# A change to a kernel

A Trainium2 kernel in Tile. Each change is traced through the code before it is run; then its result is given, and at the end why.

## The inputs

From the reference program:

~~~python
D_MODEL = 1024
BATCH = 1
SEQ = 1024
DEPTH = 1
CONV_WIDTH = D_MODEL
CONV_K = 3
HEAD_DIM = 64
N_Q_HEADS = 8
N_KV_HEADS = 2
GQA_GROUP = N_Q_HEADS // N_KV_HEADS
WINDOW = 128
BLOCK = WINDOW
ROPE_THETA = 10000.0
Q_WIDTH = N_Q_HEADS * HEAD_DIM
KV_WIDTH = N_KV_HEADS * HEAD_DIM
D_FF = 2816
FFN_CONV_K = 3
EPS = 1e-5
IN_SIZES = (CONV_WIDTH, CONV_WIDTH, CONV_WIDTH, Q_WIDTH, KV_WIDTH, KV_WIDTH, D_MODEL, D_MODEL)
IN_WIDTH = sum(IN_SIZES)
IN_SPLITS = tuple(int(c) for c in np.cumsum(IN_SIZES)[:-1])
kernel_name = "hybrid_shortconv_swa_sinks_convffn"
_drawn_inputs = setup_inputs
def setup_inputs(seed: int = 0) -> dict:
    key = jax.random.key(seed)
    ks = jax.random.split(key, 20)
    f32 = jnp.float32
    def nrm(k, shape, scale):
        return jax.random.normal(k, shape, f32) * scale
    x = jax.random.normal(ks[0], (BATCH, SEQ, D_MODEL), f32)
    positions = jnp.broadcast_to(jnp.arange(SEQ, dtype=jnp.int32), (BATCH, SEQ))
    return {
        "x": x,
        "positions": positions,
        "norm_mix_w": 1.0 + nrm(ks[1], (DEPTH, D_MODEL), 0.02),
        "w_in": nrm(ks[2], (DEPTH, D_MODEL, IN_WIDTH), D_MODEL ** -0.5),
        "b_in": nrm(ks[3], (DEPTH, IN_WIDTH), 0.02),
        "conv_mix_w": nrm(ks[4], (DEPTH, CONV_K, CONV_WIDTH), CONV_K ** -0.5),
        "w_conv_out": nrm(ks[5], (DEPTH, CONV_WIDTH, D_MODEL), CONV_WIDTH ** -0.5),
        "w_attn_out": nrm(ks[6], (DEPTH, Q_WIDTH, D_MODEL), Q_WIDTH ** -0.5),
        "b_attn_out": nrm(ks[7], (DEPTH, D_MODEL), 0.02),
        "sinks": nrm(ks[8], (DEPTH, N_Q_HEADS), 1.0),
        "w_mix_out": nrm(ks[9], (DEPTH, D_MODEL, D_MODEL), D_MODEL ** -0.5),
        "norm_ffn_w": 1.0 + nrm(ks[10], (DEPTH, D_MODEL), 0.02),
        "w_ffn_up": nrm(ks[11], (DEPTH, D_MODEL, 2 * D_FF), D_MODEL ** -0.5),
        "ffn_conv_w": nrm(ks[12], (DEPTH, FFN_CONV_K, D_FF), FFN_CONV_K ** -0.5),
        "ffn_conv_b": nrm(ks[13], (DEPTH, D_FF), 0.02),
        "w_ffn_down": nrm(ks[14], (DEPTH, D_FF, D_MODEL), D_FF ** -0.5),
        "norm_final_w": 1.0 + nrm(ks[15], (D_MODEL,), 0.02),
    }
def setup_inputs(seed=0):
    import zlib
    import numpy as np
    out = dict(_drawn_inputs(seed))
    spreads = {}
    factors = {'norm_mix_w': 2.783,
     'b_attn_out': 44.096,
     'sinks': 64.0,
     'norm_ffn_w': 12.652,
     'ffn_conv_b': 17.574,
     'norm_final_w': 8.172,
     'b_in': 3.464}
    for name, (base, spread) in spreads.items():
        noise = np.random.default_rng([zlib.crc32(name.encode()), seed]).standard_normal(out[name].shape)
        drawn = base * np.exp(spread * noise) if base else spread * noise
        out[name] = __import__('jax').numpy.asarray(drawn.astype(out[name].dtype))
    for name, factor in factors.items():
        out[name] = (out[name] * factor).astype(out[name].dtype)
    return out
~~~

## The kernel

This version passes the check below. Parts that the changes do not touch are left out, as marked.

~~~python
from contextlib import ExitStack
import numpy as np
import concourse.bass as bass
import concourse.tile as tile
from concourse import mybir
from concourse._compat import with_exitstack
F32 = mybir.dt.float32
F32R = mybir.dt.float32r
I32 = mybir.dt.int32
AF = mybir.ActivationFunctionType
ALU = mybir.AluOpType
P = 128
D = 1024
T = 1024
KC = D // P
NT = T // P
DFF = 2816
NF = DFF // P
NG = NF // 2
HD = 64
WIN = 128
EPS = 1e-5
N_ACT = 16
N_TMP = 2
N_WARM = (16, 2, 5)
SCALE = HD ** -0.5
MAGIC = 12582912.0
TWO_PI = 6.283185307179586
NEG = -3.0e38
COL_BIN = 0
COL_CW = COL_BIN + 46
COL_BAO = COL_CW + 24
COL_FW = COL_BAO + 8
COL_FB = COL_FW + 3 * NF
COL_SINK = COL_FB + NF
N_COL = COL_SINK + 8
CST_ID = 0
CST_FREQ = 128
CST_MASK = CST_FREQ + 32
N_CST = CST_MASK + 512
U_Q, U_K, U_V = 0, 4, 5
U_C, U_X, U_B = 6, 14, 22
U_GC, U_GA = 30, 38
def pieces_of_inv_two_pi(n):
    from fractions import Fraction
    rest = 1 / (2 * Fraction(314159265358979323846264338327950288419716939937510, 10 ** 50))
    out = []
    for _ in range(n):
        e = 0
        while rest * Fraction(2) ** e < 2 ** 11:
            e += 1
        k = int(rest * Fraction(2) ** e)
        out.append(float(Fraction(k) / Fraction(2) ** e))
        rest -= Fraction(k) / Fraction(2) ** e
    return out
@with_exitstack
def hybrid_kernel(ctx, tc, x, pos, cst, pcol, norms, w_in, w_ao, w_co, w_mix, w_up, w_down, out):
    nc = tc.nc
    const = ctx.enter_context(tc.tile_pool(name="const", bufs=1))
    small = ctx.enter_context(tc.tile_pool(name="small", bufs=3))
    actp = ctx.enter_context(tc.tile_pool(name="actp", bufs=N_ACT))
    tmpp = ctx.enter_context(tc.tile_pool(name="tmpp", bufs=N_TMP))
    rawp = ctx.enter_context(tc.tile_pool(name="rawp", bufs=2))
    dram = ctx.enter_context(tc.tile_pool(name="dram", bufs=1, space=bass.MemoryType.DRAM))
    psum = tc.alloc_tile_pool(name="psum", bufs=4, space=bass.MemoryType.PSUM)
    midp = tc.alloc_tile_pool(name="midp", bufs=2)
    wp = tc.alloc_tile_pool(name="wp", bufs=3)
    big = tc.alloc_tile_pool(name="big", bufs=1, side="right")
    def act(name, dt=F32, shape=(P, T)):
        return actp.tile(list(shape), dt, name=name, tag="act")
    def tmp(name, dt=F32, shape=(P, T)):
        return tmpp.tile(list(shape), dt, name=name, tag="tmp")
    def mid(name, dt=F32, shape=(P, 4, T)):
        return midp.tile(list(shape), dt, name=name, tag="mid")
    def ps(name, shape=(P, T)):
        return psum.tile(list(shape), F32, name=name, tag="mm")
    cst_sb = const.tile([P, N_CST], F32, name="cst_sb")
    pcol_sb = const.tile([P, N_COL], F32, name="pcol_sb")
    ident = cst_sb[:, CST_ID:CST_ID + P]
    masks = [cst_sb[:, CST_MASK + 256 * i:CST_MASK + 256 * (i + 1)] for i in range(2)]
    eps = const.tile([P, 1], F32, name="eps")
    def pc(i):
        return pcol_sb[:, i:i + 1]
    def norm_weights(i):
        wb = act(f"nw{i}")
        tc.keep_in_program_order(nc.scalar.dma_start(wb, norms[i:i + 1, :].broadcast_to([P, D])))
        return wb
    def load_unit(src, name):
        raw = rawp.tile([P, 1024], F32, name=f"raw_{name}", tag="raw")
        nc.sync.dma_start(raw, src)
        return raw
    def split_unit(raw, name, spare=False, eng=None):
        if spare:
            hi, lo = act(f"wh_{name}", F32R), act(f"wl_{name}", F32R)
        else:
            hl = wp.tile([P, 2, 1024], F32R, name=f"w_{name}", tag="w")
            hi, lo = hl[:, 0], hl[:, 1]
        split(raw, hi, lo, eng)
        return hi, lo
    def unit(src, name, spare=False):
        return split_unit(load_unit(src, name), name, spare)
    def split(src, hi, lo, eng=None):
        first = nc.scalar.copy(hi, src)
        (eng or nc.vector).tensor_sub(lo, src, hi.bitcast(F32))
        return first
    def mm3(dst, ah, al, bh, bl, first, last):
        nc.tensor.matmul(dst, ah, bh, start=first, stop=False)
        nc.tensor.matmul(dst, ah, bl, start=False, stop=False)
        nc.tensor.matmul(dst, al, bh, start=False, stop=last)
    def rstd_of(sums, name):
        st = small.tile([P, 6], F32, name=f"st_{name}", tag="st")
        if len(sums) > 1:
            nc.vector.tensor_add(st[:, 0:1], sums[0], sums[1])
            sums = [st[:, 0:1]]
        nc.scalar.activation(st[:, 2:3], sums[0], AF.Sqrt, bias=eps, scale=1.0 / D)
        nc.vector.tensor_scalar(st[:, 1:2], sums[0], 1.0 / D, EPS, op0=ALU.mult, op1=ALU.add)
        nc.vector.reciprocal(st[:, 3:4], st[:, 2:3])
        nc.vector.scalar_tensor_tensor(st[:, 4:5], st[:, 3:4], st[:, 1:2], st[:, 3:4], op0=ALU.mult, op1=ALU.mult)
        nc.vector.tensor_scalar(st[:, 4:5], st[:, 4:5], -0.5, 1.5, op0=ALU.mult, op1=ALU.add)
        nc.vector.tensor_mul(st[:, 5:6], st[:, 3:4], st[:, 4:5])
        return st[:, 5:6]
    def square_sum(xt, junk, name):
        ss = small.tile([P, 1], F32, name=f"ss_{name}", tag="ss", bufs=4)
        nc.scalar.activation(junk, xt, AF.Square, accum_out=ss)
        return ss
    def norm_rows(xt, wb, name):
        y = act(f"y_{name}")
        r = rstd_of([square_sum(xt, y, name)], name)
        nc.vector.scalar_tensor_tensor(y, xt, r, wb, op0=ALU.mult, op1=ALU.mult)
        return y
    turned = {}
    def norm_cols(y, u, t, name, step=None):
        if step is not True:
            tp = turned[name] = ps(f"tp_{name}", (P, KC, P))
            for kc in range(KC):
                nc.tensor.transpose(tp[:, kc], y[:, kc * P:(kc + 1) * P], ident)
        if step is not False:
            cols = slice(t * P, (t + 1) * P)
            split(turned[name], u[:, 0, :, cols], u[:, 1, :, cols])
    def gemm_part(acc, w, u, cols, kcs=range(KC)):
        for kc in kcs:
            f = slice(kc * P, (kc + 1) * P)
            mm3(acc[:, cols], w[0][:, f], w[1][:, f], u[:, 0, kc, cols], u[:, 1, kc, cols], kc == 0, kc == KC - 1)
    halves = [slice(h * 512, (h + 1) * 512) for h in range(2)]
    def gemm_feat(w, u, name):
        acc = ps(f"ps_{name}")
        for cols in halves:
            gemm_part(acc, w, u, cols)
        return acc
    def rope_angles():
# ... lines 151 to 155 left out
        a1r, ri, a2 = a1.bitcast(F32R), ri.bitcast(I32), ang
        yield v.tensor_copy(posf, posi)
        yield v.tensor_mul(ang, posf.unsqueeze(2).broadcast_to([P, NT, 32]),
                           cst_sb[:, CST_FREQ:CST_FREQ + 32].unsqueeze(1).broadcast_to([P, NT, 32]))
        yield v.tensor_copy(a1r, ang)
        yield v.tensor_sub(ang, ang, a1)
        yield v.tensor_scalar_mul(f, a1, c[0])
        yield v.tensor_copy(ri, f)
        yield v.tensor_copy(rr, ri)
        yield v.tensor_sub(acc, f, rr)
        v = nc.gpsimd
        for a, ci in ((a2, c[0]), (a1, c[1]), (a2, c[1]), (a1, c[2])):
            yield v.tensor_scalar_mul(f, a, ci)
            yield v.tensor_scalar_add(rr, f, MAGIC)
            yield v.tensor_scalar_sub(rr, rr, MAGIC)
            yield v.tensor_sub(f, f, rr)
            yield v.tensor_add(acc, acc, f)
        v = nc.vector
        for a, ci in ((a2, c[2]), (a1, c[3]), (a2, c[3]), (a1, c[4])):
            yield v.scalar_tensor_tensor(acc, a, ci, acc, op0=ALU.mult, op1=ALU.add)
        yield v.tensor_scalar_add(f, acc, MAGIC)
        yield v.tensor_scalar_sub(f, f, MAGIC)
        yield v.tensor_sub(ang, acc, f)
        yield v.tensor_scalar_add(acc, acc, 0.25)
        yield v.tensor_scalar_add(f, acc, MAGIC)
        yield v.tensor_scalar_sub(f, f, MAGIC)
        yield v.tensor_sub(rr, acc, f)
        for i in range(2):
            for dst, src, sign in ((cost, rr, 1), (sint, ang, 2 * i - 1)):
                nc.scalar.activation(dst[:, :, :, i], src.unsqueeze(2).broadcast_to([P, NT, 2, 32]), AF.Sin, scale=sign * TWO_PI)
        tables.extend([cost, sint])
    def turn_on(n=99):
        for _ in zip(range(n), angles):
            pass
    def rope_table(src, name):
        tp = ps(f"tp_{name}", (P, NT, P))
        for t in range(NT):
            nc.tensor.transpose(tp[:, t], src[:, t].rearrange("p a b f -> p (a b f)"), ident)
        dst = act(name)
        nc.scalar.copy(dst, tp.rearrange("p t q -> p (t q)"))
        return dst
    posi = const.tile([P, NT], I32, name="posi")
    warm = const.tile([P, 1], F32, name="warm")
    posf = const.tile([P, NT], F32, name="posf")
    u = big.tile([P, 2, KC, T], F32R, name="u1", tag="u")
    tables = []
    angles = rope_angles()
    xts, ys, early, ps_early = {}, {}, {}, {}
    zero = const.tile([P, 512], mybir.dt.bfloat16, name="zero")
    def keep_warm(n):
        z = ps("warm_up", (P, 512))
        for _ in range(n):
            nc.tensor.matmul(z, zero[:, :P], zero, start=True, stop=True)
    def load_x(t):
        xts[t] = act(f"x_{t}")
        nc.sync.dma_start(xts[t], x[t * P:(t + 1) * P, :])
    def rows_of(t):
        ys[t] = norm_rows(xts[t], wb, f"a{t}")
    def cols_of(t, step=None):
        norm_cols(ys[t], u, t, f"a{t}", step)
    def part(name, qt):
        if qt == 0:
            ps_early[name] = ps(f"ps_{name}")
        cols = slice(qt * 256, (qt + 1) * 256)
        for a, b in ((0, 0), (1, 0), (0, 1)):
            for kc in range(KC):
                f = slice(kc * P, (kc + 1) * P)
                nc.tensor.matmul(ps_early[name][:, cols], early[name][a][:, f], u[:, b, kc, cols],
                                 start=(a + b + kc) == 0, stop=b == 1 and kc == KC - 1)
    with tc.manual_schedule(engines={mybir.EngineType.PE, mybir.EngineType.Activation, mybir.EngineType.DVE, mybir.EngineType.SP, mybir.EngineType.Pool}):
        nc.vector.memset(eps, EPS)
        nc.scalar.activation(warm, eps, AF.Sqrt)
        nc.gpsimd.memset(zero, 0.0)
        keep_warm(N_WARM[0])
        load_x(0)
        nc.scalar.dma_start(posi, pos)
        nc.scalar.dma_start(cst_sb[:, CST_FREQ:CST_MASK], cst[:, CST_FREQ:CST_MASK])
        wb = act("nw0")
        nc.sync.dma_start(wb, norms[0:1, :].broadcast_to([P, D]))
        load_x(1)
        nc.sync.dma_start(cst_sb[:, :CST_FREQ], cst[:, :CST_FREQ])
# ... lines 237 to 246 left out
        keep_warm(N_WARM[1])
        cols_of(0, True)
        early["k"] = split_unit(raw_k, "k", eng=nc.gpsimd)
        turn_on(5)
        cols_of(1)
        keep_warm(N_WARM[2])
        raw_q1 = load_unit(w_in[U_Q + 1], "q1")
        load_x(5)
        load_x(6)
# ... lines 256 to 263 left out
        cols_of(2)
        early["q1"] = split_unit(raw_q1, "q1")
        rows_of(4)
        part("q0", 0)
# ... lines 268 to 291 left out
    def rope_load(acc, col, name):
        r, sw = act(f"r_{name}"), act(f"sw_{name}")
        nc.scalar.activation(r, acc, AF.Identity, bias=pc(col))
        for b in range(4):
            o = b ^ 1
            nc.gpsimd.dma_start(sw[b * 32:(b + 1) * 32], r[o * 32:(o + 1) * 32])
        return r, sw, name
    def rope(part):
        r, sw, name = part
        q = tmp(f"q_{name}")
        nc.vector.tensor_mul(q, r, cos)
        nc.vector.tensor_mul(sw, sw, sin)
        nc.vector.tensor_add(q, q, sw)
        return q
# ... lines 306 to 310 left out
    def rope_keys(part):
        k = rope(part)
        for g in range(2):
            split(k[own[g]], ks[g][own[g]], kl[own[g]])
        for g in range(2):
            nc.vector.tensor_copy(ks[g][other[g]], ks[g][own[g]].bitcast(F32))
    def rope_queries(part, c):
        q = rope(part)
        for g in range(2):
            split(q[own[g]], qs[g][own[g], c], qs[g][other[g], c])
# ... lines 321 to 334 left out
    nc.scalar.activation(vraw, pv, AF.Identity, bias=pc(COL_BIN + U_V))
# ... lines 336 to 338 left out
    w_fill, ps_fill = {}, {}
    def fill_split(f, raw):
        w_fill[f] = split_unit(raw, f"fill{f}")
    def fill_part(f, h, kcs):
        if h == 0 and kcs[0] == 0:
            ps_fill[f] = ps(f"ps_fill{f}")
        gemm_part(ps_fill[f], w_fill[f], u, halves[h], kcs)
    def fill_evict(f):
        col, alloc = fillers[f]
        filled[f] = alloc(f"fill{f}")
        return nc.scalar.activation(filled[f], ps_fill[f], AF.Identity, bias=pc(COL_BIN + col))
    class Step:
        def __init__(self, i):
            self.n, self.g = steps[i]
            self.name = f"{self.n}{self.g}"
            self.queries = slice(self.n * P, (self.n + 1) * P)
        def scores(self):
            rows, g = own[self.g], self.g
            w0 = max(0, self.n - 1) * P
            kc = slice(w0, w0 + 256)
            self.s = ps(f"s{self.name}", (P, 4, 256))
            for c in range(4):
                nc.tensor.matmul(self.s[:, c], qs[g][:, c, self.queries], ks[g][:, kc], start=True, stop=False)
                nc.tensor.matmul(self.s[:, c], qs[g][rows, c, self.queries], kl[rows, kc], start=False, stop=True)
        def maxima(self):
            self.p = tmp(f"p{self.name}", F32, (P, 4, 256))
            self.st = st = small.tile([P, 5, 4], F32, name=f"sm{self.name}", tag="sm")
            for c in range(4):
                nc.vector.tensor_tensor_reduce(
                    out=self.p[:, c], in0=self.s[:, c], in1=masks[0 if self.n == 0 else 1], scale=SCALE,
                    scalar=pc(COL_SINK + 4 * self.g + c), op0=ALU.add, op1=ALU.max, accum_out=st[:, 0, c:c + 1])
            nc.vector.tensor_scalar_mul(st[:, 1], st[:, 0], -1.0)
            nc.vector.tensor_add(st[:, 3], st[:, 1], pcol_sb[:, COL_SINK + 4 * self.g:COL_SINK + 4 * self.g + 4])
        def exps(self):
            p, st = self.p, self.st
            for c in range(4):
                nc.scalar.activation(p[:, c], p[:, c], AF.Exp, bias=st[:, 1, c:c + 1], accum_out=st[:, 2, c:c + 1])
            nc.scalar.activation(st[:, 4], st[:, 3], AF.Exp)
        def norms(self):
            p, st = self.p, self.st
            nc.vector.tensor_add(st[:, 2], st[:, 2], st[:, 4])
            nc.vector.reciprocal(st[:, 3], st[:, 2])
            nc.vector.tensor_mul(p, p, st[:, 3].unsqueeze(2).broadcast_to([P, 4, 256]))
        def turn(self):
            self.pt = pt = ps(f"pt{self.name}", (P, 2, 4, P))
            for k2 in range(2):
                for c in range(4):
                    nc.tensor.transpose(pt[:, k2, c], self.p[:, c, k2 * P:(k2 + 1) * P], ident)
        def split(self):
            self.hl = [act(f"p{x}{self.name}", F32R, (P, 2, 4, P)) for x in "hl"]
            split(self.pt, *self.hl)
        def values(self):
            n0 = max(0, self.n - 1)
            self.o = ps(f"o{self.name}", (P, 4, P))
            for i in range(4):
                nc.tensor.matmul(self.o, vs[self.g][:, n0 + i // 2], self.hl[i % 2][:, i // 2], start=i == 0, stop=i == 3)
        def rest(self):
            self.os = act(f"os{self.name}", F32, (P, 4, P))
            r = other[self.g]
            return nc.scalar.copy(self.os[r], self.o[r])
        def total(self):
            r = own[self.g]
            nc.vector.tensor_add(self.os[r], self.o[r], self.os[other[self.g]])
        def store(self):
            r = own[self.g]
            return split(self.os[r], qs[0][r, :, self.queries], qs[1][r, :, self.queries])
# ... lines 405 to 416 left out
    with tc.manual_schedule(engines={mybir.EngineType.PE, mybir.EngineType.Activation, mybir.EngineType.DVE}):
# ... lines 418 to 426 left out
        for i, step in enumerate(st):
# ... lines 428 to 453 left out
            if f + 1 in raws and h == 1:
                fill_split(f + 1, raws[f + 1])
            if i == len(st) - 3:
                raw_ao = [load_unit(w_ao[q], f"ao{q}") for q in range(2)]
            if i == len(st) - 1:
                wa = [split_unit(raw_ao[0], "ao0")]
            step.values()
        st[-1].rest()
        st[-1].total()
        after_attention = st[-1].store().ins
        wa.append(split_unit(raw_ao[1], "ao1"))
    gas = filled[:8]
    def conv_c(i):
        c = tmp(f"c{i}")
        nc.scalar.activation(c, gemm_feat(unit(w_in[U_C + i], f"c{i}"), u, f"c{i}"), AF.Identity, bias=pc(COL_BIN + U_C + i))
        return c
    def conv_x(i, c, px=None):
        if px is None:
            px = gemm_feat(unit(w_in[U_X + i], f"x{i}"), u, f"x{i}")
        nc.vector.scalar_tensor_tensor(c, px, pc(COL_BIN + U_X + i), c, op0=ALU.add, op1=ALU.mult)
        t = tmp(f"cv{i}")
        nc.vector.tensor_scalar_mul(t, c, pc(COL_CW + 2 * 8 + i))
        nc.vector.scalar_tensor_tensor(t[:, 1:], c[:, :-1], pc(COL_CW + 8 + i), t[:, 1:], op0=ALU.mult, op1=ALU.add)
        nc.vector.scalar_tensor_tensor(t[:, 2:], c[:, :-2], pc(COL_CW + i), t[:, 2:], op0=ALU.mult, op1=ALU.add)
        return t
    def conv_b(i, t, z):
        pb = gemm_feat(unit(w_in[U_B + i], f"b{i}"), u, f"b{i}")
        nc.vector.scalar_tensor_tensor(t, pb, pc(COL_BIN + U_B + i), t, op0=ALU.add, op1=ALU.mult)
        split(t, z[:, i % 2, 0], z[:, i % 2, 1])
    t_0 = conv_x(0, filled[8], ps_fill[9])
    ms = gas
    for q in range(4):
        if q > 1:
            wa.append(unit(w_ao[q], f"ao{q}"))
        for jj in range(2):
            j = 2 * q + jj
# ... lines 490 to 492 left out
            for cols in halves:
                for c in range(4):
                    f = slice((jj * 4 + c) * P, (jj * 4 + c + 1) * P)
                    mm3(ya[:, cols], wa[q][0][:, f], wa[q][1][:, f], qs[0][:, c, cols], qs[1][:, c, cols], c == 0, c == 3)
            nc.vector.scalar_tensor_tensor(ms[j], ya, pc(COL_BAO + j), gas[j], op0=ALU.add, op1=ALU.mult)
    ycs = [None] * 8
    zs = [None] * 4
    def conv_out(gr, hc):
        wc = unit(w_co[gr, hc], f"co{gr}{hc}")
        z = zs[gr]
        for jj in range(4):
            j = 4 * hc + jj
            yp = ps(f"yp{gr}{j}")
            for cols in halves:
                for k2 in range(2):
                    f = slice(k2 * 512 + jj * P, k2 * 512 + (jj + 1) * P)
                    mm3(yp[:, cols], wc[0][:, f], wc[1][:, f], z[:, k2, 0, cols], z[:, k2, 1, cols], k2 == 0, k2 == 1)
            if gr == 0:
                ycs[j] = act(f"yc{j}")
                nc.vector.tensor_copy(ycs[j], yp)
            else:
                nc.vector.tensor_add(ycs[j], yp, ycs[j])
    for gr in range(4):
        z = zs[gr] = mid(f"z{gr}", F32R, (P, 2, 2, T))
        if gr == 0:
            t = t_0
        else:
            c = conv_c(2 * gr)
            conv_out(gr - 1, 0)
# ... lines 522 to 528 left out
    def gate_conv(j):
        gs = tmp(f"gc{j}")
        nc.scalar.activation(gs, gemm_feat(unit(w_in[U_GC + j], f"gc{j}"), u, f"gc{j}"), AF.Sigmoid, bias=pc(COL_BIN + U_GC + j))
        return gs
    def merge(j, gs):
        nc.vector.tensor_mul(gs, gs, ycs[j])
        nc.vector.tensor_add(gs, gs, ms[j])
        hi, lo = act(f"mh{j}", F32R), act(f"ml{j}", F32R)
        split(gs, hi, lo)
        merged.append((hi, lo))
    def token_tile(pairs, wts, t, name):
        yp = ps(f"{name}_{t}")
        tok = slice(t * P, (t + 1) * P)
        for hc in range(2):
            dst = yp[:, hc * 512:(hc + 1) * 512]
            for k, (hi, lo) in enumerate(pairs):
                wh, wl = wts[k // 2][hc]
                f = slice((k % 2) * 512, (k % 2 + 1) * 512)
                mm3(dst, hi[:, tok], lo[:, tok], wh[:, f], wl[:, f], k == 0, k == len(pairs) - 1)
        return yp
    def token_weights(w, gr, name, spare=False):
        return [unit(w[gr, hc], f"{name}{gr}{hc}", spare) for hc in range(2)]
    x1 = [None] * NT
    def add_first(t, yp):
        if t % 4 == 0:
            x1m = mid(f"x1_{t // 4}")
            for i in range(4):
                x1[t + i] = x1m[:, i]
        xr = tmp(f"xr{t}")
        tc.keep_in_program_order(nc.sync.dma_start(xr, x[t * P:(t + 1) * P, :]))
        nc.vector.tensor_add(x1[t], yp, xr)
    def add_next(t, yp):
        nc.vector.tensor_add(x1[t], yp, x1[t])
    def token_group(pairs, w, gr, name, add):
        wts = [token_weights(w, gr, name)]
        for t in range(NT):
            add(t, token_tile(pairs, wts, t, f"{name}p{gr}"))
# ... lines 566 to 575 left out
        merge(j, gate_conv(j))
    for j in range(6, 8):
        merge(j, gate_conv(j))
    tc.keep_in_program_order(nc.scalar.activation(warm, eps, AF.Sqrt))
    token_group(merged[2:4], w_mix, 1, "mx", add_next)
    wb = norm_weights(1)
    big.release()
    blka = tc.alloc_tile_pool(name="blka", bufs=8, side="right", reuse_waits="tile")
    xsp = dram.tile([NT, P, D], F32, name="xsp")
    hsp = dram.tile([NF, P, T], F32, name="hsp")
    def blk(pool, name, dt=F32R, shape=(P, 4, 512)):
        return pool.tile(list(shape), dt, name=name, tag="blk")
    uf = {}
    bs = {}
    banks1 = []
    def bank1(name, shape=(P, 512)):
        return banks1[0].tile(list(shape), F32, name=name, tag="mm")
    def rows2(t):
        ys[t] = norm_rows(x1[t], wb, f"b{t}")
        nc.gpsimd.dma_start(xsp[t], x1[t])
    def cols2(t):
        th, cols = t // 4, slice(t % 4 * P, (t % 4 + 1) * P)
        for kh in range(2):
            if (kh, th) not in uf:
                uf[kh, th] = blk(blka, f"uf{kh}{th}", F32)
            tp = ps(f"tp_b{t}{kh}", (P, 4, P)) if t < 6 else bank1(f"tp_b{t}{kh}", (P, 4, P))
            for kc in range(4):
                nc.tensor.transpose(tp[:, kc], ys[t][:, (kh * 4 + kc) * P:(kh * 4 + kc + 1) * P], ident)
            nc.scalar.copy(uf[kh, th][:, :, cols], tp)
    def parts_of(pool, key, name):
        if key not in bs:
            bs[key] = blk(pool, f"b{name}h"), blk(pool, f"b{name}l")
        return bs[key]
    def block_parts(pool, key, src, cols, name):
        hi, lo = parts_of(pool, key, name)
        split(src, hi[:, :, cols], lo[:, :, cols])
    whole = slice(0, 512)
    wts = [token_weights(w_mix, 2, "mx", True), token_weights(w_mix, 3, "mx")]
    raws_up, parts_up, sums_up = {}, {}, {}
    where = {1: 0, 2: 1, 4: 2}
    def load_up(p):
        pools = (rawp, "raw") if p == 0 else (actp, "act")
        raws_up[p] = [pools[0].tile([P, 2, 512], F32, name=f"ru{p}{i}", tag=pools[1]) for i in range(2)]
        for i in range(2):
            nc.sync.dma_start(raws_up[p][i], w_up[2 * p + 1 - i])
    def block_of(p, i):
        return raws_up[p][i // 2][:, (0, 1, 1, 0)[i]]
    def sum_up(p, j, eng):
        if p not in sums_up:
            sums_up[p] = [act(f"su{p}{i}", F32, (P, 2, 512)) for i in range(2)] if p == 0 else blk(blkb, f"su{p}", F32)
        st = sum_of(p)
        a, b = {1: (block_of(p, 3), block_of(p, 2)), 2: (st[0], block_of(p, 0)),
                3: (block_of(p, 0), block_of(p, 3)), 4: (st[1], block_of(p, 1))}[j]
        eng.tensor_add(st[j - 1], a, b)
    def sum_of(p):
        t = sums_up[p]
        return [t[i // 2][:, i % 2] if p == 0 else t[:, i] for i in range(4)]
    def prep_up(p, q, eng=None, step=None):
        eng = eng or nc.vector
        src = None
        if step != 1:
            for j in {6: (1, 2), 7: (3,), 3: (4,)}.get(q, ()):
                sum_up(p, j, eng)
            parts_up[p, q] = act(f"pu{p}{q}", F32R, (P, 2, 512))
        src = block_of(p, where[q]) if q in where else sum_of(p)[{5: 0, 6: 1, 7: 2, 3: 3}[q]]
        t = parts_up[p, q]
        if step != 1:
            nc.scalar.copy(t[:, 0], src)
        if step != 0:
            nc.vector.tensor_sub(t[:, 1], src, t[:, 0].bitcast(F32))
    banks, tabs = {}, {}
    factor = {1: "11", 2: "21", 3: "22", 4: "t4", 5: "t1", 6: "t2", 7: "t3"}
    bank_of = {1: "z", 2: "z", 6: "w", 7: "x", 4: "x", 5: "y", 3: "y"}
    def bank(p, q):
        key = p, bank_of[q]
        if key not in banks:
            banks[key] = bank1(f"p{key[1]}{p}")
        return banks[key]
    def product(p, q):
        dst, w, (bh, bl) = bank(p, q), parts_up[p, q], bs[factor[q]]
        more = q in (2, 4, 3)
        for kc in range(4):
            f = slice(kc * P, (kc + 1) * P)
            first, last = kc == 0 and not more, kc == 3
            for i, (a, b) in enumerate(((w[:, 0, f], bh), (w[:, 0, f], bl), (w[:, 1, f], bh))):
                nc.tensor.matmul(dst, a, b[:, kc], start=first and i == 0, stop=last and i == 2, skip_group_check=more)
    v = nc.vector
    def copy_first(p):
        tabs[p] = act(f"uv{p}", F32, (P, 2, 512)), rawp.tile([P, T], F32, name=f"ga{p}", tag="raw"), tmp(f"gt{p}")
        nc.scalar.copy(tabs[p][0][:, 0], banks[p, "z"])
    def take_v(p):
        uv = tabs[p][0]
        v.tensor_sub(uv[:, 0], banks[p, "w"], uv[:, 0])
    def take_u(p):
        uv = tabs[p][0]
        v.tensor_add(uv[:, 1], banks[p, "x"], uv[:, 0])
    def take_22(p):
        uv, a, _ = tabs[p]
        v.tensor_sub(a[:, 512:], uv[:, 1], banks[p, "y"])
    def take_21(p):
        uv, a, t = tabs[p]
        v.tensor_add(a[:, :512], banks[p, "x"], uv[:, 0])
        nc.scalar.activation(t, a, AF.Identity, bias=pc(COL_FB + p), scale=pc(COL_FW + 2 * NF + p))
    def taps(p):
        _, a, t = tabs[p]
        v.scalar_tensor_tensor(t[:, 1:], a[:, :-1], pc(COL_FW + NF + p), t[:, 1:], op0=ALU.mult, op1=ALU.add)
        v.scalar_tensor_tensor(t[:, 2:], a[:, :-2], pc(COL_FW + p), t[:, 2:], op0=ALU.mult, op1=ALU.add)
    def silu(p):
        t = tabs[p][2]
        nc.scalar.activation(t, t, AF.Silu)
    def take_12(p):
        uv = tabs[p][0]
        v.tensor_sub(uv[:, 0], banks[p, "y"], uv[:, 0])
    def gated(p):
        uv, _, t = tabs[p]
        v.tensor_mul(t[:, :512], banks[p, "z"], t[:, :512])
        v.tensor_mul(t[:, 512:], uv[:, 0], t[:, 512:])
        nc.gpsimd.dma_start(hsp[p], t)
    steps_of = {1: [(1, copy_first)], 6: [(1, take_v)], 7: [(1, take_u)], 5: [(1, take_22)], 2: [],
                4: [(1, take_21), (2, taps), (3, silu)], 3: [(1, take_12), (3, gated)]}
    for t in range(NT):
        add_next(t, token_tile(merged[4:8], wts, t, "mxp2"))
        rows2(t)
        if t > 1:
            cols2(t - 2)
        if t == 4:
            load_up(0)
        if t == 6:
            for kh, key in ((0, "11"), (1, "21")):
                block_parts(blka, key, uf[kh, 0], whole, key)
            prep_up(0, 1)
            prep_up(0, 2)
    wp.release()
    midp.release()
    psum.release()
    banks1.append(tc.alloc_tile_pool(name="psum1", bufs=8, space=bass.MemoryType.PSUM, reuse_waits="tile"))
    blkb = tc.alloc_tile_pool(name="blkb", bufs=7, reuse_waits="tile")
    tn = {}
    def token_sums(h, eng):
        c = slice(h * 256, (h + 1) * 256)
        b11, b12, b21, b22 = [uf[k][:, :, c] for k in ((0, 0), (0, 1), (1, 0), (1, 1))]
        tn[1, h] = tmp(f"tn1{h}", F32, (P, 4, 256))
        tn[3, h] = act(f"tn3{h}", F32, (P, 4, 256))
        eng.tensor_sub(tn[1, h], b11, b12)
        yield block_parts(blkb, "t1", tn[1, h], c, "t1")
        eng.tensor_add(tn[1, h], tn[1, h], b22)
        yield block_parts(blkb, "t2", tn[1, h], c, "t2")
        eng.tensor_sub(tn[3, h], b12, b22)
        yield block_parts(blkb, "t3", tn[3, h], c, "t3")
        yield eng.tensor_sub(tn[1, h], b21, tn[1, h])
    g0, g1 = token_sums(0, nc.gpsimd), token_sums(1, nc.vector)
    product(0, 1)
    copy_first(0)
    load_up(1)
    cols2(6)
    product(0, 2)
    next(g0)
    cols2(7)
    prep_up(1, 1)
    prep_up(1, 2)
    product(1, 1)
    copy_first(1)
    next(g1)
    next(g0)
    next(g1)
    prep_up(0, 6, nc.gpsimd)
    product(1, 2)
    load_up(2)
    prep_up(1, 6, nc.gpsimd)
    next(g0)
    next(g1)
    prep_up(0, 7)
    prep_up(1, 7)
    prep_up(0, 5)
    prep_up(1, 5)
    block_parts(blka, "22", uf[1, 1], whole, "22")
    next(g0)
    next(g1)
    for h in range(2):
        block_parts(blka, "t4", tn[1, h], slice(h * 256, (h + 1) * 256), "t4")
    KEEP, EARLY = 5, 3
    begun, weights_down = {}, {}
    def down_parts(c, half, early=False):
        if c not in weights_down:
            raw = act(f"rd{half}{c}")
            nc.sync.dma_start(raw.rearrange("p (h n) -> p h n", h=2), w_down[c // 2].rearrange("h p (b n) -> p b h n", b=2)[:, c % 2])
            if early:
                w = [act(f"wd{half}{c}{i}", F32R) for i in range(2)]
            else:
                t = blk(blka, f"wd{half}{c}", F32R, (P, 2, T))
                w = [t[:, 0], t[:, 1]]
            split(raw, *w)
        else:
            w = weights_down[c]
        hr = rawp.tile([P, 512], F32, name=f"hr{half}{c}", tag="raw")
        nc.sync.dma_start(hr, hsp[c, :, half * 512:(half + 1) * 512])
        h = act(f"hp{half}{c}", F32R, (P, 2, 512))
        split(hr, h[:, 0], h[:, 1])
        return h, w
    LEAD = 6
    order = [(p, q) for q in (6, 7, 5, 4, 3) for p in range(2)]
    order += [(p, q) for p in range(2, NF) for q in (1, 6, 7, 5, 2, 4, 3)]
    made = set(parts_up)
    with tc.manual_schedule(engines={mybir.EngineType.PE, mybir.EngineType.Activation, mybir.EngineType.DVE, mybir.EngineType.SP}):
        for n in range(len(order) + 3):
            if n < len(order):
                product(*order[n])
            for lag in (1, 2, 3):
                if 0 <= n - lag < len(order):
                    p1, q1 = order[n - lag]
                    for l, step in steps_of[q1]:
                        if l == lag:
                            step(p1)
            for step in (1, 0):
                m = n + LEAD - step
                if m < len(order) and order[m] not in made:
                    if order[m][1] == 7 and step == 0 and order[m][0] + 1 < NF and order[m][0] + 1 not in raws_up:
                        load_up(order[m][0] + 1)
                    prep_up(*order[m], step=step)
            m = n + LEAD - len(order)
            if m >= 0 and m % 2 == 0 and m < 2 * EARLY:
                begun[m // 2] = down_parts(m // 2, 0, True)
    wb = norm_weights(2)
    squares = act("squares")
    def down_products(yp, i, c, hc, part):
        h, w = part
        tok = slice(i * P, (i + 1) * P)
        cols = slice(hc * 512, (hc + 1) * 512)
        mm3(yp[hc], h[:, 0, tok], h[:, 1, tok], w[0][:, cols], w[1][:, cols], c == turns[0], c == turns[-1])
    def finish(t, yp, pieces, products):
        rows = slice(t * P, (t + 1) * P)
        xt, y = tmp(f"xt{t}"), act(f"y_f{t}")
        nc.sync.dma_start(xt, xsp[t])
        sums = []
        for i, cols in enumerate(pieces):
            products(cols)
            for hc in range(cols.start // 512, cols.stop // 512):
                nc.vector.tensor_add(xt[:, halves[hc]], yp[hc], xt[:, halves[hc]])
            sums.append(square_sum(xt[:, cols], squares[:, cols], f"f{t}{i}"))
            nc.vector.tensor_mul(y[:, cols], xt[:, cols], wb[:, cols])
        r = rstd_of(sums, f"f{t}")
        if t == NT - 1:
            nc.scalar.mul(y[:, halves[0]], y[:, halves[0]], r)
            nc.sync.dma_start(out[rows, halves[0]], y[:, halves[0]])
            nc.vector.tensor_scalar_mul(y[:, halves[1]], y[:, halves[1]], r)
            nc.scalar.dma_start(out[rows, halves[1]], y[:, halves[1]])
        else:
            nc.scalar.mul(y, y, r)
            nc.sync.dma_start(out[rows, :], y)
    for half in range(2):
        yps = [[bank1(f"dnp{half}{i}{hc}") for hc in range(2)] for i in range(4)]
        turns = list(range(NF)) if half == 0 else list(range(NF - KEEP, NF)) + list(range(NF - KEEP))
        for c in turns[:-KEEP]:
            part = begun.pop(c) if c in begun else down_parts(c, half)
            weights_down.pop(c, None)
            for i in range(4):
                for hc in range(2):
# ... lines 833 to 838 left out
        for i in range(4):
            last = half == 1 and i == 3
            def products(cols):
                for hc in range(cols.start // 512, cols.stop // 512):
                    for c, part in kept:
                        down_products(yps[i], i, c, hc, part)
            finish(half * 4 + i, yps[i], halves if last else [slice(0, D)], products)
    blkb.release()
    blka.release()
    banks1[0].release()
def _units_of_columns(w, starts):
    cols = np.concatenate([np.asarray(s) for s in starts])
    v = w[:, cols].reshape(KC, P, len(starts), P)
    return np.ascontiguousarray(v.transpose(2, 1, 0, 3)).reshape(len(starts), P, KC * P)
def _units_of_row_pairs(w):
    n = w.shape[0] // (2 * P)
    v = w.reshape(n, 2, P, 2, 512)
    return np.ascontiguousarray(v.transpose(0, 3, 2, 1, 4)).reshape(n, 2, P, 1024)
def _layout(x, positions, norm_mix_w, w_in, b_in, conv_mix_w, w_conv_out, w_attn_out, b_attn_out, sinks,
# ... lines 858 to 867 left out
    ups = []
    for i in range(NF):
        ups += [i * P + a(P), DFF + i * P + a(P)]
    cols = [
        b_in[0][np.stack(starts, 1)],
        conv_mix_w[0].reshape(3 * 8, P).T,
        b_attn_out[0].reshape(8, P).T,
        ffn_conv_w[0].reshape(3 * NF, P).T,
        ffn_conv_b[0].reshape(NF, P).T,
        np.broadcast_to(sinks[0][None, :], (P, 8)),
    ]
    cst = np.zeros((P, N_CST), np.float32)
    cst[:, CST_ID:CST_ID + P] = np.eye(P, dtype=np.float32)
    q, k = a(P)[:, None], a(256)[None, :]
    cst[:, CST_MASK:CST_MASK + 256] = np.where(k <= q, 0.0, NEG)
    rel = q + P - k
    cst[:, CST_MASK + 256:CST_MASK + 512] = np.where((rel >= 0) & (rel < WIN), 0.0, NEG)
    expo = -(2.0 * a(32)) / HD
    cst[:, CST_FREQ:CST_FREQ + 32] = np.power(10000.0, expo).astype(np.float32)
# ... lines 887 to 899 left out
def kernel(**inputs):
# ... lines 901 to 905 left out
    for name, v in laid.items():
        v = np.ascontiguousarray(v)
        arrays[f"in_{name}"] = v
        args.append(nc.dram_tensor(f"in_{name}", v.shape, mybir.dt.from_np(v.dtype), kind="ExternalInput").ap())
    args.append(nc.dram_tensor("out_0", (T, D), F32, kind="ExternalOutput").ap())
    with tile.TileContext(nc, schedule_with_timeline_sim=True) as tc:
        hybrid_kernel(tc, *args)
    r = _run(nc, [arrays], core_ids=[0])
    return np.asarray(r.results[0]["out_0"]).reshape(1, T, D)
~~~

## The check

Each version is built for the chip and then run in the instruction-level simulator with its race detector on. The run must end, and the outputs must be finite and agree with the reference within bounds. A version can fail by a data race, a semaphore race, a deadlock, NaN or inf, wrong values, a read of memory that it has not written, or a refusal by the build. The simulator fills memory that was never written with NaN and refuses most reads of bytes that still belong to an earlier tile. Tile gives a tile its slot at its first write; tiles of one tag take their slots in the order in which the code first writes them, while other ready work may be reordered; a deadlock over slots is found when the kernel is built.

## Change 1, to the kernel above

~~~diff
--- before.py
+++ after.py
@@ -65,6 +65,8 @@
     psum = tc.alloc_tile_pool(name="psum", bufs=4, space=bass.MemoryType.PSUM)
     midp = tc.alloc_tile_pool(name="midp", bufs=2)
     wp = tc.alloc_tile_pool(name="wp", bufs=3)
+    edge = ctx.enter_context(tc.tile_pool(name="edge", bufs=1, side="right"))
+    edge.tile([P, 744], F32, name="edge")
     big = tc.alloc_tile_pool(name="big", bufs=1, side="right")
     def act(name, dt=F32, shape=(P, T)):
         return actp.tile(list(shape), dt, name=name, tag="act")
@@ -123,8 +125,8 @@
         ss = small.tile([P, 1], F32, name=f"ss_{name}", tag="ss", bufs=4)
         nc.scalar.activation(junk, xt, AF.Square, accum_out=ss)
         return ss
-    def norm_rows(xt, wb, name):
-        y = act(f"y_{name}")
+    def norm_rows(xt, wb, name, alloc=act):
+        y = alloc(f"y_{name}")
         r = rstd_of([square_sum(xt, y, name)], name)
         nc.vector.scalar_tensor_tensor(y, xt, r, wb, op0=ALU.mult, op1=ALU.mult)
         return y
@@ -591,7 +593,7 @@
     def bank1(name, shape=(P, 512)):
         return banks1[0].tile(list(shape), F32, name=name, tag="mm")
     def rows2(t):
-        ys[t] = norm_rows(x1[t], wb, f"b{t}")
+        ys[t] = norm_rows(x1[t], wb, f"b{t}", tmp)
         nc.gpsimd.dma_start(xsp[t], x1[t])
     def cols2(t):
         th, cols = t // 4, slice(t % 4 * P, (t % 4 + 1) * P)
@@ -613,6 +615,7 @@
     wts = [token_weights(w_mix, 2, "mx", True), token_weights(w_mix, 3, "mx")]
     raws_up, parts_up, sums_up = {}, {}, {}
     where = {1: 0, 2: 1, 4: 2}
+    PLAIN = 2
     def load_up(p):
         pools = (rawp, "raw") if p == 0 else (actp, "act")
         raws_up[p] = [pools[0].tile([P, 2, 512], F32, name=f"ru{p}{i}", tag=pools[1]) for i in range(2)]
@@ -622,22 +625,22 @@
         return raws_up[p][i // 2][:, (0, 1, 1, 0)[i]]
     def sum_up(p, j, eng):
         if p not in sums_up:
-            sums_up[p] = [act(f"su{p}{i}", F32, (P, 2, 512)) for i in range(2)] if p == 0 else blk(blkb, f"su{p}", F32)
+            sums_up[p] = [act(f"su{p}{i}", F32, (P, 2, 512)) for i in range(2)] if p == PLAIN else blk(blkb, f"su{p}", F32)
         st = sum_of(p)
         a, b = {1: (block_of(p, 3), block_of(p, 2)), 2: (st[0], block_of(p, 0)),
                 3: (block_of(p, 0), block_of(p, 3)), 4: (st[1], block_of(p, 1))}[j]
         eng.tensor_add(st[j - 1], a, b)
     def sum_of(p):
         t = sums_up[p]
-        return [t[i // 2][:, i % 2] if p == 0 else t[:, i] for i in range(4)]
+        return [t[i // 2][:, i % 2] if p == PLAIN else t[:, i] for i in range(4)]
     def prep_up(p, q, eng=None, step=None):
         eng = eng or nc.vector
         src = None
         if step != 1:
-            for j in {6: (1, 2), 7: (3,), 3: (4,)}.get(q, ()):
+            for j in {6: (1, 2), 7: (3,), 3: (4,)}.get(q, ()) if p >= PLAIN else ():
                 sum_up(p, j, eng)
             parts_up[p, q] = act(f"pu{p}{q}", F32R, (P, 2, 512))
-        src = block_of(p, where[q]) if q in where else sum_of(p)[{5: 0, 6: 1, 7: 2, 3: 3}[q]]
+        src = block_of(p, q) if p < PLAIN else block_of(p, where[q]) if q in where else sum_of(p)[{5: 0, 6: 1, 7: 2, 3: 3}[q]]
         t = parts_up[p, q]
         if step != 1:
             nc.scalar.copy(t[:, 0], src)
@@ -647,18 +650,21 @@
     factor = {1: "11", 2: "21", 3: "22", 4: "t4", 5: "t1", 6: "t2", 7: "t3"}
     bank_of = {1: "z", 2: "z", 6: "w", 7: "x", 4: "x", 5: "y", 3: "y"}
     def bank(p, q):
-        key = p, bank_of[q]
+        key = p, q[0] if p < PLAIN else bank_of[q]
         if key not in banks:
             banks[key] = bank1(f"p{key[1]}{p}")
         return banks[key]
     def product(p, q):
-        dst, w, (bh, bl) = bank(p, q), parts_up[p, q], bs[factor[q]]
-        more = q in (2, 4, 3)
+        if p < PLAIN:
+            w, (bh, bl), more, done = parts_up[p, q[1]], bs[q[2]], q[1] in (1, 2), q[1] in (1, 2)
+        else:
+            w, (bh, bl), more, done = parts_up[p, q], bs[factor[q]], q in (2, 4, 3), True
+        dst = bank(p, q)
         for kc in range(4):
             f = slice(kc * P, (kc + 1) * P)
-            first, last = kc == 0 and not more, kc == 3
+            first, last = kc == 0 and not more, kc == 3 and done
             for i, (a, b) in enumerate(((w[:, 0, f], bh), (w[:, 0, f], bl), (w[:, 1, f], bh))):
-                nc.tensor.matmul(dst, a, b[:, kc], start=first and i == 0, stop=last and i == 2, skip_group_check=more)
+                nc.tensor.matmul(dst, a, b[:, kc], start=first and i == 0, stop=last and i == 2, skip_group_check=p >= PLAIN and more)
     v = nc.vector
     def copy_first(p):
         tabs[p] = act(f"uv{p}", F32, (P, 2, 512)), rawp.tile([P, T], F32, name=f"ga{p}", tag="raw"), tmp(f"gt{p}")
@@ -691,8 +697,22 @@
         v.tensor_mul(t[:, :512], banks[p, "z"], t[:, :512])
         v.tensor_mul(t[:, 512:], uv[:, 0], t[:, 512:])
         nc.gpsimd.dma_start(hsp[p], t)
+    def plain_first(p):
+        tabs[p] = None, rawp.tile([P, T], F32, name=f"ga{p}", tag="raw"), tmp(f"gt{p}")
+        nc.scalar.copy(tabs[p][1][:, :512], banks[p, "x"])
+    def plain_rest(p):
+        _, a, t = tabs[p]
+        nc.scalar.copy(a[:, 512:], banks[p, "y"])
+        nc.scalar.activation(t, a, AF.Identity, bias=pc(COL_FB + p), scale=pc(COL_FW + 2 * NF + p))
+    def plain_gated(p):
+        t = tabs[p][2]
+        v.tensor_mul(t[:, :512], banks[p, "z"], t[:, :512])
+        v.tensor_mul(t[:, 512:], banks[p, "w"], t[:, 512:])
+        nc.gpsimd.dma_start(hsp[p], t)
     steps_of = {1: [(1, copy_first)], 6: [(1, take_v)], 7: [(1, take_u)], 5: [(1, take_22)], 2: [],
-                4: [(1, take_21), (2, taps), (3, silu)], 3: [(1, take_12), (3, gated)]}
+                4: [(1, take_21), (2, taps), (3, silu)], 3: [(1, take_12), (3, gated)],
+                ("x", 2, "21"): [(1, plain_first)], ("y", 2, "22"): [(1, plain_rest), (2, taps), (3, silu)],
+                ("w", 1, "22"): [(3, plain_gated)]}
     for t in range(NT):
         add_next(t, token_tile(merged[4:8], wts, t, "mxp2"))
         rows2(t)
@@ -703,56 +723,41 @@
         if t == 6:
             for kh, key in ((0, "11"), (1, "21")):
                 block_parts(blka, key, uf[kh, 0], whole, key)
-            prep_up(0, 1)
+            prep_up(0, 3)
             prep_up(0, 2)
     wp.release()
     midp.release()
     psum.release()
     banks1.append(tc.alloc_tile_pool(name="psum1", bufs=8, space=bass.MemoryType.PSUM, reuse_waits="tile"))
     blkb = tc.alloc_tile_pool(name="blkb", bufs=7, reuse_waits="tile")
-    tn = {}
-    def token_sums(h, eng):
-        c = slice(h * 256, (h + 1) * 256)
-        b11, b12, b21, b22 = [uf[k][:, :, c] for k in ((0, 0), (0, 1), (1, 0), (1, 1))]
-        tn[1, h] = tmp(f"tn1{h}", F32, (P, 4, 256))
-        tn[3, h] = act(f"tn3{h}", F32, (P, 4, 256))
-        eng.tensor_sub(tn[1, h], b11, b12)
-        yield block_parts(blkb, "t1", tn[1, h], c, "t1")
-        eng.tensor_add(tn[1, h], tn[1, h], b22)
-        yield block_parts(blkb, "t2", tn[1, h], c, "t2")
-        eng.tensor_sub(tn[3, h], b12, b22)
-        yield block_parts(blkb, "t3", tn[3, h], c, "t3")
-        yield eng.tensor_sub(tn[1, h], b21, tn[1, h])
-    g0, g1 = token_sums(0, nc.gpsimd), token_sums(1, nc.vector)
-    product(0, 1)
-    copy_first(0)
+    def token_sums():
+        b11, b12, b21, b22 = [uf[k] for k in ((0, 0), (0, 1), (1, 0), (1, 1))]
+        def first(pool, key, src):
+            bs[key] = [blk(pool, f"b{key}h")]
+            nc.scalar.copy(bs[key][0], src)
+        def second(pool, key, src):
+            bs[key].append(blk(pool, f"b{key}l"))
+            v.tensor_sub(bs[key][1], src, bs[key][0].bitcast(F32))
+        v.tensor_sub(b11, b11, b12)
+        yield first(blkb, "t1", b11)
+        v.tensor_sub(b12, b12, b22)
+        yield first(blkb, "t3", b12)
+        yield second(blkb, "t1", b11)
+        v.tensor_add(b22, b22, b11)
+        yield
+        yield second(blka, "t3", b12)
+        yield first(blka, "t2", b22)
+        yield v.tensor_sub(b21, b21, b22)
+        yield second(blkb, "t2", b22)
+        yield first(blka, "t4", b21)
+        yield second(blkb, "t4", b21)
+    sums = token_sums()
     load_up(1)
-    cols2(6)
-    product(0, 2)
-    next(g0)
-    cols2(7)
-    prep_up(1, 1)
-    prep_up(1, 2)
-    product(1, 1)
-    copy_first(1)
-    next(g1)
-    next(g0)
-    next(g1)
-    prep_up(0, 6, nc.gpsimd)
-    product(1, 2)
-    load_up(2)
-    prep_up(1, 6, nc.gpsimd)
-    next(g0)
-    next(g1)
-    prep_up(0, 7)
-    prep_up(1, 7)
-    prep_up(0, 5)
-    prep_up(1, 5)
-    block_parts(blka, "22", uf[1, 1], whole, "22")
-    next(g0)
-    next(g1)
-    for h in range(2):
-        block_parts(blka, "t4", tn[1, h], slice(h * 256, (h + 1) * 256), "t4")
+    beside = {0: lambda: (prep_up(0, 0), prep_up(0, 1), cols2(6)), 1: lambda: (prep_up(1, 3), prep_up(1, 2)),
+              2: lambda: (prep_up(1, 0), prep_up(1, 1)), 3: lambda: (cols2(7), block_parts(blkb, "12", uf[0, 1], whole, "12")),
+              4: lambda: (block_parts(blkb, "22", uf[1, 1], whole, "22"), load_up(2))}
+    for n in range(10):
+        beside[5 + n] = lambda: next(sums)
     KEEP, EARLY = 5, 3
     begun, weights_down = {}, {}
     def down_parts(c, half, early=False):
@@ -773,9 +778,9 @@
         split(hr, h[:, 0], h[:, 1])
         return h, w
     LEAD = 6
-    order = [(p, q) for q in (6, 7, 5, 4, 3) for p in range(2)]
-    order += [(p, q) for p in range(2, NF) for q in (1, 6, 7, 5, 2, 4, 3)]
-    made = set(parts_up)
+    order = [(p, q) for p in range(PLAIN) for q in (("x", 3, "11"), ("x", 2, "21"), ("z", 0, "11"), ("z", 1, "21"))]
+    order += [(p, q) for i in range(2) for p in range(PLAIN) for q in ((("y", 3, "12"), ("w", 0, "12")), (("y", 2, "22"), ("w", 1, "22")))[i]]
+    order += [(p, q) for p in range(PLAIN, NF) for q in (1, 6, 7, 5, 2, 4, 3)]
     with tc.manual_schedule(engines={mybir.EngineType.PE, mybir.EngineType.Activation, mybir.EngineType.DVE, mybir.EngineType.SP}):
         for n in range(len(order) + 3):
             if n < len(order):
@@ -783,12 +788,14 @@
             for lag in (1, 2, 3):
                 if 0 <= n - lag < len(order):
                     p1, q1 = order[n - lag]
-                    for l, step in steps_of[q1]:
+                    for l, step in steps_of.get(q1, ()):
                         if l == lag:
                             step(p1)
+            if n in beside:
+                beside[n]()
             for step in (1, 0):
                 m = n + LEAD - step
-                if m < len(order) and order[m] not in made:
+                if m < len(order) and order[m][0] >= PLAIN:
                     if order[m][1] == 7 and step == 0 and order[m][0] + 1 < NF and order[m][0] + 1 not in raws_up:
                         load_up(order[m][0] + 1)
                     prep_up(*order[m], step=step)
~~~

### Trace

1. Hunks, in order.
- New right-side pool `edge` with one `[P, 744]` F32 tile (2976 bytes per partition), below `big`.
- `norm_rows` takes `alloc`; `rows2` passes `tmp`, so `ys[t]` moves from tag "act" (16 slots) to "tmp" (2).
- `PLAIN = 2`: pairs 0 and 1 lose the sums. `sum_up` takes act tiles only for p == 2, else `blk(blkb, f"su{p}", F32)`.
- `prep_up`, `bank`, `product` get a plain branch with keys such as `("x", 3, "11")`.
- New `plain_first`, `plain_rest`, `plain_gated`; new keys in `steps_of`.
- At t == 6, `prep_up(0, 3)` replaces `prep_up(0, 1)`.
- `token_sums` is rewritten in place over `uf`, with parts spread over `blka` (8 slots) and `blkb` (7); `beside` runs it at n = 5..14.
- `order` changes; `made` becomes a test on p.

2. Does `edge` fit? Printed tiles, rounded up to 32 bytes: const 2688+704+32+32+32+32+1024 = 4544; small 96+128+288 = 512; act 65536, tmp 8192, raw 8192, midp 32768, wp 24576, `u` 65536, together 204800. The sum is 209856, and with 2976 it is 212832. The Trainium skill's SBUF page gives about 208 KiB usable. It fits on the printed lines with next to nothing to spare; unprinted allocations (rope_angles, lines 306 to 334) are not guessed at. Later `blka` is 65536, exactly `big`, and `blkb` is 57344, exactly midp plus wp. Nothing reads `edge`.

3. Can two tmp slots hold `ys`? At t = 2, `rows2(2)` wants a third slot while `ys[0]` is still to be read by `cols2(0)`, which the code writes afterwards. That loop stands outside `manual_schedule`, so the transposes of `ys[0]` are ready work and may go ahead; they need only a PSUM slot. `ys[1]` goes the same way at t = 3. At the end `ys[6]` and `ys[7]` hold both slots until `cols2(6)` at n = 0 and `cols2(7)` at n = 3; the first `gt0` write is `plain_rest(0)` at n = 13. No jam.

4. Are plain operands written before their products?
- n = 0, 1 use `parts_up[0,3]` and `[0,2]`, from t == 6.
- n = 2, 3 use `[0,0]`, `[0,1]`, from `beside[0]`.
- n = 4, 5 come from `beside[1]`; n = 6, 7 from `beside[2]`.
- n = 8..11 use "12", written at n = 3 after `cols2(7)`; n = 12..15 use "22", written at n = 4.
- `ga0` takes a raw slot at `plain_first(0)`, n = 2; all four reads of the p = 0 raws are emitted by n = 0.

All present.

5. Are the values right? In the old path, `take_22` yields `a` from blocks whose signs cancel to block 3 times 12 plus block 2 times 22; the plain `y` forms exactly that, and `x` block 3 times 11 plus block 2 times 21. The start flag comes with q[1] in (0, 3), the stop flag with q[1] in (1, 2). Each group has its own bank, as the skill's PSUM page wants of groups that are open at once on the same partitions and each opened with a clear. In `token_sums`, t1 = b11 - b12, t3 = b12 - b22, t2 = b22 + t1, t4 = b21 - t2: the old sums. The in-place writes begin at n = 5, after "12" and "22" were split. The numbers agree.

6. Eight PSUM slots: x0, two for `cols2(6)`, z0, two for `cols2(7)`, x1, z1, y0, w0, y1, w1. The transposes and x0, x1 are evacuated early, leaving six at n = 15. Pair 2 then takes z2 and w2 at n = 16, 17, and x2 at n = 18. y0 is released by `plain_rest(0)` at n = 13, y1 at n = 15, z0 and w0 by `plain_gated(0)` at n = 16. Enough.

7. Do blka's slots work? The first eight tiles are uf00, uf10, uf01, uf11, b11h, b11l, b21h, b21l: full. Generator step k runs at n = 4 + k.
- Step 5 (n = 9) writes t3l: uf00 was last read by `v.tensor_add(b22, b22, b11)` in step 4, so its slot is free.
- Step 6 writes t2h: uf01 was last read in step 5. Slots come from a free pool, so uf10 being live does not matter.
- Step 9 writes t4h: uf11 was last read in step 8.
- After step 10, uf10 is dead.

blka then holds 11h, 11l, 21h, 21l, t3l, t2h, t4h, with one slot free.

8. And blkb's seven? First writes in order: 12h, 12l (n = 3), 22h, 22l (n = 4), t1h (n = 5), t3h (n = 6), t1l (n = 7). Full. Step 8 (n = 12) writes t2l: "12" had its last product at n = 11, `("w", 0, "12")` of p = 1, so two slots return. Step 10 (n = 14) writes t4l into the other. So far so good. blkb now holds 22h, 22l, t1h, t1l, t3h, t2l, t4l: seven of seven.

9. Who else takes blkb? `sum_up(p, j, eng)` for p = 3: `sums_up[p] = ... if p == PLAIN else blk(blkb, f"su{p}", F32)`. For p = 2 the two act tiles serve. Order indices: p = 2 is 16..22, p = 3 starts at 23, and (3, 6) is 24; `prep_up(3, 6, step=0)` is emitted at n = 18 with j = 1, the first write of su3. It needs an eighth blkb slot.

10. Could one of the seven be released first? `factor = {1: "11", 2: "21", 3: "22", 4: "t4", 5: "t1", 6: "t2", 7: "t3"}` makes every pair up to p = 21 read 22, t4, t1, t2 and t3. Their last reads are products of p = 21. `product(3, 6)` reads `parts_up[3, 6]`, whose source is `sum_of(3)`, hence su3. PE, ACT and DVE are under `manual_schedule` in this loop, so the p = 21 products cannot pass it, and they need su21 anyway. su3 waits for a release that itself waits for su3. The free slot of step 7 belongs to blka, a different pool, so it does not help.

11. Remaining places: `load_up(2)` at n = 4 and `load_up(3)` at the (2, 7) preparation precede their readers. `steps_of.get(q1, ())` covers plain keys without steps. The elementwise work on PSUM uses ACT and DVE; `plain_gated` takes one PSUM input per multiply, which the skill's PSUM page allows.

12. Weighing: sums, banks, tmp slots and values close; space is tight but fits on the printed lines. The certain fault is in blkb, where seven permanent factor parts leave no slot for `su3`, on every schedule. The build is expected to find the slot deadlock before any simulation.

Verdict before the run: it deadlocks (chance of passing: 4 in 100).

### Result

The version deadlocked.

~~~text
DeadlockException: Deadlock detected!
Tile su3_5868 (needed by I-5869, InstTensorTensor from kernel.py::632) is waiting for a slot of tag 'blk' of pool 'blkb' (bufs=7); all of that tag's slots are held by b22h_5606, b22l_5607, bt1h_5627, bt1l_5660, bt2l_5741, bt3h_5646, bt4l_5784.
If the tiles on a line above must be live at the same time, raise bufs= for their tag or give some of them another tag.
  line 918, in kernel: with tile.TileContext(nc, schedule_with_timeline_sim=True) as tc:
~~~

## Trying a fix

Steps 8 to 10 found this fault. The message's seven holders, b22h, b22l, bt1h, bt1l, bt2l, bt3h and bt4l, are step 8's list, and su3 is step 9's eighth request. Step 7's spare slot is in blka, so the sums must take it.

~~~diff
--- before.py
+++ after.py
@@ -626,5 +626,5 @@
     def sum_up(p, j, eng):
         if p not in sums_up:
-            sums_up[p] = [act(f"su{p}{i}", F32, (P, 2, 512)) for i in range(2)] if p == PLAIN else blk(blkb, f"su{p}", F32)
+            sums_up[p] = [act(f"su{p}{i}", F32, (P, 2, 512)) for i in range(2)] if p == PLAIN else blk(blka, f"su{p}", F32)
         st = sum_of(p)
         a, b = {1: (block_of(p, 3), block_of(p, 2)), 2: (st[0], block_of(p, 0)),
~~~

blka keeps seven factor parts after uf10's last read at n = 14, and su3 is first written at n = 18, so it takes the eighth slot. Later sums pass that slot on, as they did in blkb before the change; the tile size is unchanged. Down weights reach blka after the pair loop. Act stays within its 16 by recount. The remaining risk is a fault that the deadlock hid, such as a race or a left-out line. Chance of passing: 88 in 100.

The patched version passed the check.

The run confirms that `su3` and the later sums can take their slot from `blka`; the patched version was not run on a chip. The patch cures the fault and gives up only the spare slot of `blka`. "so the sums must take it" is too strong: `su2` already uses act tiles, and giving the later sums such tiles is another place to mend, which no run tried.

## Why change 1 failed

The rule is that a first write waits for a free slot of its own tag and pool; it comes from the check's description and the message. Before the change `blkb` held six long-lived parts, those of t1, t2 and t3, and its seventh slot passed from one pair's sums to the next. The change filled that seventh slot with a lasting part and left the spare in the other pool.

On a chip. The build stops while the instructions are being ordered, so no program exists and nothing reaches a chip.

The trace in hindsight. Steps 8 to 10 decided it: the holders and the eighth request match the message.

Step 6 says "leaving six at n = 15". y0 was released at n = 13, so z0, w0, z1, w1 and y1 remain, five, until `plain_rest(1)` in that turn. Step 10 says "every pair up to p = 21" reads the parts through `factor`. Pairs 0 and 1 take `bs[q[2]]`, so it is pairs 2 to 21. Neither changes the outcome.

The open doubts on the fit of `edge` (step 2, which left unprinted allocations aside), the two tmp slots, the PSUM slots and the values are settled by the patched version, which passed and keeps those lines.

To carry over. When a change moves long-lived tiles between pools, count for each pool the tiles that stay live through the later loop, and check that the pool from which the loop's recurring tile is drawn keeps a free slot for it.
